# A change to a kernel

A Trainium2 kernel in raw Bass. Each change is traced through the code before it is run; then its result is given, and at the end why.

## The inputs

From the reference program:

~~~python
D_MODEL = 1024
BATCH = 1
SEQ = 256
DEPTH = 2
CHUNK = 64
Q_BLOCK = 128
P_DIM = 256
MLA_HEADS = 8
MLA_NOPE = 64
MLA_ROPE = 32
MLA_V = 64
Q_LORA = 256
KV_LORA = 256
ROPE_BASE = 10000.0
SB_HEADS = 8
SB_DIM = 64
FOX_HEADS = 16
FOX_DIM = 64
D_FF = ((-(-8 * D_MODEL // 3)) + 255) // 256 * 256
DEEPNORM_ALPHA = (2.0 * DEPTH) ** 0.25
DEEPNORM_BETA = (8.0 * DEPTH) ** -0.25
N_EVEN = (DEPTH + 1) // 2
N_ODD = DEPTH // 2
IN_A = Q_LORA + KV_LORA + MLA_ROPE
IN_B = 3 * SB_HEADS * SB_DIM
IN_C = 3 * FOX_HEADS * FOX_DIM + FOX_HEADS
MIX_A = MLA_HEADS * MLA_V + SB_HEADS * SB_DIM
MIX_C = FOX_HEADS * FOX_DIM
DEPTH_2 = 1
D_MIX = D_MODEL
RET_HEADS = 4
RET_DK = 128
RET_DV = 128
RET_CHUNK = 128
NSA_HEADS = 8
NSA_KV_GROUPS = 2
NSA_HPG = NSA_HEADS // NSA_KV_GROUPS
NSA_DH = 64
CMP_LEN = 32
CMP_STRIDE = 16
CMP_HID = 256
SEL_BLOCK = 64
SEL_TOPN = 16
WINDOW = 512
FORCED_SCORE = 1e9
ROPE_THETA = 10000.0
PEER_HEADS = 8
PEER_NKEYS = 128
PEER_TOPK = 16
PEER_DQ = 256
def setup_inputs(seed=0):
    out = dict(first_inputs(seed))
    for name, value in second_inputs(seed + 1).items():
        if name != "x":
            out[name + "_2"] = value
    return out
def setup_inputs(seed=0):
    import zlib
    import numpy as np
    out = dict(_drawn_inputs(seed))
    spreads = {}
    factors = {'a_q_norm': 8.0,
     'a_kv_norm': 8.0,
     'ple_b_gate': 8.0,
     'b_ada_2': 3.448,
     'g_norm_mix_2': 8.0,
     'pe_cmp_k_2': 8.0,
     'pe_cmp_v_2': 8.0,
     'w_cmp_k1_2': 3.569,
     'b_cmp_k1_2': 8.0,
     'w_cmp_k2_2': 3.546,
     'b_cmp_v1_2': 40.966,
     'g_norm_ffn_2': 7.647,
     'g_norm_final_2': 7.789}
    for name, (base, spread) in spreads.items():
        noise = np.random.default_rng([zlib.crc32(name.encode()), seed]).standard_normal(out[name].shape)
        drawn = base * np.exp(spread * noise) if base else spread * noise
        out[name] = __import__('jax').numpy.asarray(drawn.astype(out[name].dtype))
    for name, factor in factors.items():
        out[name] = (out[name] * factor).astype(out[name].dtype)
    return out
~~~

## The kernel

This version passes the check below. Parts that the changes do not touch are left out, as marked.

~~~python
from contextlib import ExitStack
import numpy as np
import concourse.bass as bass
from concourse import mybir
F32 = mybir.dt.float32
F32R = mybir.dt.float32r
U32 = mybir.dt.uint32
ALU = mybir.AluOpType
ACT = mybir.ActivationFunctionType
AX = mybir.AxisListType
ENG = mybir.EngineType
P = 128
S = 256
NT = S // P
D = 1024
KD = D // P
HALF = 512
F = 2816
KF = F // P
ALPHA = 4.0 ** 0.25
NH = 8
DH = 64
FOXH = 16
CHUNK = 64
NOPE, ROPE = 64, 32
QKD = NOPE + ROPE
RH, RDK = 4, 128
NCB = (S - 32) // 16 + 1
CMPH = 256
# ... lines 30 to 39 left out
KEEP = {}
# ... lines 41 to 57 left out
class Lane:
    def __init__(self, nc, engine, name):
        self.e, self.sem, self.n, self.seen = engine, nc.alloc_semaphore(f"{name}_done"), 0, {}
    def did(self, instruction):
        instruction.then_inc(self.sem, 1)
        self.n += 1
        return (self.sem, self.n)
    def wait(self, *results):
        for r in results:
            if r is None:
                continue
            sem, value = r
            if self.seen.get(id(sem), 0) < value:
                self.e.wait_ge(sem, value)
                self.seen[id(sem)] = value
def build(nc, a, out, dbg=None):
# ... lines 74 to 76 left out
    T, C, V, G = pe.e, act.e, dve.e, pool.e
    lanes = (pe, act, dve, pool)
    base = ExitStack()
    def barrier(who=lanes):
        for lane in who:
            lane.wait(*[(o.sem, o.n) for o in lanes if o.n], used_to_now())
    def release():
        barrier((act, dve, pool))
    def sb(stack, name, shape, dt=F32):
        return stack.enter_context(nc.sbuf_tensor(name, shape, dt))
    def load(engine, dst, src, name):
        sem = nc.alloc_semaphore(f"ld_{name}")
        engine.dma_start(dst, src).then_inc(sem, 16)
        return (sem, 16)
    bank = [base.enter_context(nc.psum_tensor(f"bank{i}", [P, HALF], F32))[:, :] for i in range(8)]
# ... lines 92 to 94 left out
    xh = sb(base, "xh", [P, KD, S], F32R)
    xl = sb(base, "xl", [P, KD, S], F32R)
# ... lines 97 to 103 left out
    ident = keep[:, slice(*KEEP["ident"])]
    iota = keep[:, slice(*KEEP["iota"])]
    ones = keep[:, slice(*KEEP["ones"])]
    def vcol(name, k=0, n=1):
        return vec[:, VEC[name][0] + k:VEC[name][0] + k + n]
# ... lines 109 to 114 left out
    def load_piece(slot, q):
        src = stream[bass.ds(q, 1)].rearrange("a p n -> (a p) n")
        sp.dma_start(ring[slot][:, :], src).then_inc(landed[slot], 16)
# ... lines 118 to 129 left out
    def split(q, i=None, low=V):
# ... lines 131 to 135 left out
        C.activation(wh[q % AHEAD][:, :], ring[slot][:, :], ACT.Copy).then_inc(s_high, 1)
        low.wait_ge(s_high, s + (q + 1))
        low.tensor_tensor(wl[q % AHEAD][:, :], ring[slot][:, :], wh[q % AHEAD][:, :],
                          ALU.subtract).then_inc(s_low, 1)
    def piece_ops(q, s, products):
        T.wait_ge(s_low, s + (q + 1))
        products(wh[q % AHEAD], wl[q % AHEAD]).then_inc(s_used, 1)
    def step(products, low=V):
# ... lines 144 to 150 left out
    def mm3(o, left, right, start, stop):
        T.matmul(o, left[0], right[0], start=start, stop=False, skip_group_check=True)
        T.matmul(o, left[0], right[1], start=False, stop=False, skip_group_check=True)
        return T.matmul(o, left[1], right[0], start=False, stop=stop, skip_group_check=True)
    operand = {"ready": []}
    def need_x(k):
        if operand["ready"]:
            pe.wait(operand["ready"][k // 2])
    def project(left, nk, dst, width=HALF):
        per = PIECE // width
        for k0 in range(0, nk, per):
            def products(h, l, k0=k0):
                for kk in range(min(per, nk - k0)):
                    k = k0 + kk
                    if left[0] is xh:
                        need_x(k)
                    for t in range(NT):
                        ts = slice(t * P, (t + 1) * P)
                        last = mm3(dst[t], (left[0][:, k, ts], left[1][:, k, ts]),
                                   (h[:, kk * width:(kk + 1) * width], l[:, kk * width:(kk + 1) * width]),
                                   k == 0, k == nk - 1)
                return last
            done = step(products)
        return done
    def feature_piece(dst, low=V):
        def products(h, l):
            for k in range(KD):
                need_x(k)
                last = mm3(dst, (h[:, k * P:(k + 1) * P], l[:, k * P:(k + 1) * P]),
# ... lines 180 to 190 stand in the diff
            C.dma_start(ada["tile"][n % 2][:, :], a["w_ada"][n]).then_inc(ada["sem"][n % 2], 16)
        if n >= 1:
            m = n - 1
            t = ada["tile"][m % 2]
            dve.wait((ada["sem"][m % 2], 16 * (m // 2 + 1)), ada["cond"])
            ada["done"].append(dve.did(V.tensor_tensor_reduce(
                out=t[:, :], in0=t[:, :], in1=ada["silu_c"][:, :], scale=1.0, scalar=0.0,
                op0=ALU.mult, op1=ALU.add, accum_out=mod[:, m:m + 1])))
        ada["next"] = n + 1
    def turn(src, dst_banks, ready):
        out = []
        for j in range(KD // 2):
            pe.wait(*ready[j])
            for kk in range(2):
                for t in range(NT):
                    k = 2 * j + kk
                    last = T.transpose(dst_banks[j][:, kk * S + t * P:kk * S + (t + 1) * P],
                                       src[:, t, k * P:(k + 1) * P], ident)
            out.append(pe.did(last))
# ... lines 210 to 238 stand in the diff
    uid = [0]
# ... lines 240 to 257 stand in the diff
        e = dve.did(V.tensor_scalar(var[:, :], mv[:, :, 1], 1e-5, None, ALU.add))
        r = rsqrt(rstd[:, :], var[:, :], e)
        dve.wait(r)
        normed = []
        nb = dve.did(V.scalar_tensor_tensor(nbias[:, :], mv[:, 0, 0:1], -1.0, rstd[:, 0:1], ALU.mult, ALU.mult))
        act.wait(nb)
        normed.append(act.did(C.activation(z[:, 0, :], z[:, 0, :], ACT.Identity, bias=nbias[:, 0:1], scale=rstd[:, 0:1])))
        normed.append(dve.did(V.tensor_scalar(z[:, 1, :], z[:, 1, :], mv[:, 1, 0:1], rstd[:, 1:2],
                                              ALU.subtract, ALU.mult)))
        turned = turn(z, bank[4:8], [normed] * 4)
        for t in range(NT):
            pool.wait(normed[t])
            m = pool.did(G.tensor_tensor(x[:, t, :], z[:, t, :], rows[0], ALU.mult))
            pool.wait(m)
            xd = pool.did(G.tensor_tensor(x[:, t, :], x[:, t, :], rows[1], ALU.add))
        lo = split_banks(bank[4:8], turned, lambda k: vcol(g, k), lambda k: vcol(b, k), tmp)
        return lo, xd
    def rope(dst, src, cos, sin, h, d, scope_tiles, ready, free=None):
# ... lines 276 to 282 left out
        dve.wait(*ready, free)
# ... lines 284 to 300 left out
    def deliver(j, b, done):
        src = b[:, :].rearrange("p (a t) -> p a t", a=2)
        act.wait(done)
        hi = act.did(C.activation(xh[:, 2 * j:2 * j + 2, :], src, ACT.Copy))
        dve.wait(hi)
        operand["ready"][j] = dve.did(V.tensor_tensor(xl[:, 2 * j:2 * j + 2, :], src, xh[:, 2 * j:2 * j + 2, :],
                                                      ALU.subtract))
    def softmax_heads(units, mask, scale, base, ready, before=(), own_banks=True):
        n = name("sm")
        scope = ExitStack()
# ... lines 311 to 314 left out
        sums = sb(scope, f"{n}_sum", [P, len(units), NT])
        rec = sb(scope, f"{n}_rec", [P, len(units), NT])
        masked, expd, normed, turned, moved, valued = {}, {}, {}, {}, {}, {}
        pe.wait(*ready)
        act.wait(*before)
        for st in range(len(units) + 3):
            u = st
            if u < len(units):
# ... lines 323 to 339 left out
                act.wait(mx, turned.get(u - 3))
                C.activation(pr[u % 3][:, 0:P], sc[u % 3][:, 0:P], ACT.Exp, bias=nm[:, u, 0:1],
                             accum_out=sums[:, u, 0:1])
                expd[u] = act.did(C.activation(pr[u % 3][:, P:384], sc[u % 3][:, P:384], ACT.Exp,
                                               bias=nm[:, u, 1:2], accum_out=sums[:, u, 1:2]))
# ... lines 345 to 359 left out
            if 0 <= u < len(units):
                b = bank[3 + u % 2]
                pe.wait(normed[u], moved.get(u - 2))
# ... lines 363 to 366 left out
                lane.wait(turned[u], valued.get(u - 2))
# ... lines 368 to 372 left out
            if 0 <= u < len(units):
# ... lines 374 to 376 left out
                if h % 4 == 0 and first and h >= 8:
                    pe.wait(operand["ready"][base // 2 + h // 4 - 2])
# ... lines 379 to 383 left out
    def pair_turn(dst, src, ready, banks, scale=1.0):
        done = {}
        for j in range(len(src) // 2):
            b = banks[j % len(banks)]
            pe.wait(*ready, done.get(j - len(banks)))
            for kk in range(2):
                for t in range(NT):
                    s = src[2 * j + kk](t)
                    last = T.transpose(b[0:s.shape[1], kk * S + t * P:kk * S + (t + 1) * P], s, ident)
            tr = pe.did(last)
            rows = s.shape[1]
            act.wait(tr)
            done[j] = act.did(C.activation(dst[0:rows, 2 * j:2 * j + 2, :],
                                           b[0:rows, :].rearrange("p (a t) -> p a t", a=2), ACT.Copy,
                                           scale=scale))
        return done[len(src) // 2 - 1]
    early = ExitStack()
    con = sb(early, "con", [P, EARLY["_size"]])
    def cst(nm_, lo=0, n=None):
# ... lines 403 to 405 left out
    rows = sb(layers, "rows", [P, 5, D])
    ada["tile"] = [sb(layers, f"ada{i}", [P, D]) for i in range(2)]
    ada["sem"] = [nc.alloc_semaphore(f"ada_landed{i}") for i in range(2)]
# ... lines 409 to 413 left out
    for j in range(KD // 2):
        js = slice(2 * j, 2 * j + 2)
        act.wait(ld_xt[j])
        hi = act.did(C.activation(xh[:, js, :], xt_f[:, js, :], ACT.Copy))
        dve.wait(hi)
        operand["ready"].append(dve.did(V.tensor_tensor(xl[:, js, :], xt_f[:, js, :], xh[:, js, :], ALU.subtract)))
# ... lines 420 to 423 left out
    def load_behind(used, dst, src, nm_):
        G.wait_ge(s_used, used)
        return load(G, dst, src, nm_)
    ld_con = load_behind(1, con[:, :], a["early"], "early")
    ld_x = load_behind(3, x[:, :, :], a["x_tm"], "x_tm")
    later = {}
    def debug(nm_, ap, ready):
        if dbg is not None and nm_ in dbg:
            sem = nc.alloc_semaphore(f"dbg_{nm_}")
            pool.wait(*ready)
# ... lines 434 to 448 stand in the diff
        va = sb(scope, "va", [P, NT, HALF])
        qT = sb(scope, "qa_T", [P, NH, S])
        kT = sb(scope, "ka_T", [P, NH, S])
        sqT = sb(scope, "sbq_T", [P, NH // 2, S])
        skT = sb(scope, "sbk_T", [P, NH // 2, S])
        outer2, scope = scope, ExitStack()
        cT = sb(scope, "c_t", [P, 4, S])
        ch = sb(scope, "c_h", [P, 4, S], F32R)
        cl = sb(scope, "c_l", [P, 4, S], F32R)
        cn = sb(scope, "c_n", [P, NT, HALF])
# ... lines 459 to 482 left out
        normed = []
# ... lines 484 to 489 left out
        krc = act.did(C.activation(kr_f[:, :], bank[2][0:ROPE, 0:S], ACT.Copy))
        for dst, b in ((sbq, bank[4:6]), (sbk, bank[6:8]), (sbv, bank[4:6])):
            if dst is sbv:
                pe.wait(q_out)
            y = project((xh, xl), KD, b)
            act.wait(y)
            for t in range(NT):
# ... lines 497 to 520 stand in the diff
        tk = pe.did(last)
        rd = None
        for t in range(NT):
            rd, _ = rope(kr_t[:, t:t + 1, :], bank[3][:, t * ROPE:(t + 1) * ROPE].rearrange("p (h d) -> p h d", h=1),
                         cst("cos_a", t * ROPE, ROPE), cst("sin_a", t * ROPE, ROPE), 1, ROPE, rt, [tk], rd)
        pool.wait(rd)
        for t in range(NT):
            kc = pool.did(G.tensor_copy(ka[:, t, :, NOPE:QKD], kr_t[:, t:t + 1, :].broadcast_to([P, NH, ROPE])))
        pe.wait(lo)
        y = project((ch[:, 0:2, :], cl[:, 0:2, :]), 2, bank[0:2])
# ... lines 531 to 536 stand in the diff
                         cst("cos_a", t * ROPE, ROPE), cst("sin_a", t * ROPE, ROPE), NH, ROPE, rt, [y], rd)
        pe.wait(sb_done, (act.sem, act.n))
        y = project((ch[:, 2:4, :], cl[:, 2:4, :]), 2, bank[6:8])
        act.wait(y)
        for t in range(NT):
            kn = act.did(C.activation(ka[:, t, :, 0:NOPE], bank[6 + t][:, :].rearrange("p (h d) -> p h d", h=NH), ACT.Copy))
        pe.wait(qn)
        y = project((ch[:, 2:4, :], cl[:, 2:4, :]), 2, bank[0:2])
# ... lines 545 to 547 left out
        barrier()
# ... lines 549 to 552 left out
        barrier()
        scope.close()
        scope = ExitStack()
# ... lines 556 to 562 left out
        pe.wait((act.sem, act.n), (dve.sem, dve.n), (pool.sem, pool.n))
        for h in range(NH):
# ... lines 565 to 568 left out
            zd = pe.did(T.matmul(b[:, S:384], skT[rs, h // 2, P:S], sqT[rs, h // 2, P:S], start=False,
                                 stop=False, skip_group_check=True))
            act.wait(zd)
# ... lines 572 to 577 left out
        for st in range(NH + 1):
# ... lines 579 to 604 left out
    def mixer_c():
        scope = ExitStack()
        qT = sb(scope, "foxq_T", [P, 8, S])
        kT = sb(scope, "foxk_T", [P, 8, S])
# ... lines 609 to 642 left out
        barrier()
        q1 = pair_turn(qT, [lambda t, m=m: qkv[0][:, t, m * P:(m + 1) * P] for m in range(8)], [], bank[0:4])
        k1 = pair_turn(kT, [lambda t, m=m: qkv[1][:, t, m * P:(m + 1) * P] for m in range(8)], [], bank[4:8])
        barrier()
        def heads_of(tile):
            return lambda h: tile[(h % 2) * DH:(h % 2 + 1) * DH, h // 2, :]
        q, k = heads_of(qT), heads_of(kT)
        new_operand()
        softmax_heads([(h, q(h), k(h), [qkv[2][:, s, h * DH:(h + 1) * DH] for s in range(2)],
# ... lines 652 to 658 stand in the diff
        hf = [sb(scope, f"h_full{layer}_{i}", [P, S]) for i in range(3)]
        s_silu = nc.alloc_semaphore(f"silu_done{layer}")
        s_gate = nc.alloc_semaphore(f"gate_steps{layer}")
        q0 = pos["q"]
        def tile(u, i):
            n3 = 0 if i is None else i * 3
# ... lines 665 to 667 left out
            for piece, g in ((0, ga), (1, gb)):
                if piece == 0:
                    if i is not None or u >= 3:
                        T.wait_ge(s_gate, 3 * n3 + 3 * (u - 3) + 1 if i is not None else 3 * (u - 3) + 1)
                def products(h, l, g=g):
                    for k in range(KD):
                        if i is None:
                            need_x(k)
                        last = mm3(g[:, 0:S], (h[:, k * P:(k + 1) * P], l[:, k * P:(k + 1) * P]),
                                   (xh[:, k, :], xl[:, k, :]), k == 0, k == KD - 1)
                    return last
                piece_ops(q + piece, s, products)
                split(q + piece + AHEAD, i)
                if piece == 0:
                    C.wait_ge(s_used, s + (q + 1))
                    if i is not None or u >= 3:
                        C.wait_ge(s_gate, 3 * n3 + 3 * (u - 3) + 1)
                    if i is None and u == 0:
                        act.wait(before)
                    C.activation(sg[u % 3][:, :], ga[:, 0:S], ACT.Silu).then_inc(s_silu, 1)
            V.wait_ge(s_used, s + (q + 2))
            if i is None and u == 0:
                dve.wait(before)
            V.wait_ge(s_silu, n3 + (u + 1))
            V.tensor_tensor(hf[u % 3][:, :], sg[u % 3][:, :], gb[:, 0:S], ALU.mult).then_inc(s_gate, 1)
            V.wait_ge(s_gate, 3 * n3 + (3 * u + 1))
            row = u if i is None else bass.ds(n3 + u, 1)
            hrow = hh[:, row, :] if i is None else hh[:, row, :].rearrange("p a t -> p (a t)")
            lrow = hl[:, row, :] if i is None else hl[:, row, :].rearrange("p a t -> p (a t)")
            V.tensor_copy(hrow, hf[u % 3][:, :]).then_inc(s_gate, 1)
            V.wait_ge(s_gate, 3 * n3 + (3 * u + 2))
            V.tensor_tensor(lrow, hf[u % 3][:, :], hrow, ALU.subtract).then_inc(s_gate, 1)
        for u in range(3):
            tile(u, None)
        with nc.Fori(1, KF // 3, engines=(ENG.PE, ENG.Activation, ENG.DVE)) as i:
            for u in range(3):
                tile(u, i)
# ... lines 705 to 722 stand in the diff
        pll = sb(scope, f"p_l{layer}", [P, 2, S], F32R)
        pool.wait((dve.sem, dve.n), (act.sem, act.n), (pe.sem, pe.n))
        return pf, phh, pll, load(G, pf[:, :, :], a["p_fm"][layer], f"p{layer}")
    def ple(scope, layer, last_layer, loaded, x_done):
        pf, phh, pll, ld = loaded
        u = sb(scope, f"ple_u{layer}", [P, NT, D])
        act.wait(ld)
        h = act.did(C.activation(phh[:, :, :], pf[:, :, :], ACT.Copy))
# ... lines 731 to 733 left out
        for g in range(2):
            y = project((xh, xl), KD, bank[2 * g:2 * g + 2])
            gs = slice(g * HALF, (g + 1) * HALF)
# ... lines 737 to 743 left out
        for g in range(2):
            y = project((phh, pll), 2, bank[4 + 2 * g:6 + 2 * g])
            gs = slice(g * HALF, (g + 1) * HALF)
# ... lines 747 to 751 left out
        if not last_layer:
            turned = turn(x, bank[0:4], [done[0:2], done[0:2], done[2:4], done[2:4]])
            done = [split_banks(bank[0:4], turned)]
        return done
    ada["next"] = None
    for layer, mixer in ((0, mixer_a), (1, mixer_c)):
        if layer == 1:
            pool.wait((dve.sem, dve.n))
            later["rows"] = load(G, rows[:, :, :], a["rows1"].unsqueeze(0).broadcast_to([P, 5, D]), "rows1")
# ... lines 761 to 786 stand in the diff
        ada_step()
    barrier()
    layers.close()
    mb = dve.did(V.tensor_tensor(mod[:, :], mod[:, :], vcol("b_ada", 0, 6 * KD), ALU.add))
    dve.wait(mb)
    V.scalar_tensor_tensor(gains[:, 0:KD], mod[:, KD:2 * KD], 1.0, vcol("g_mix", 0, KD), ALU.add, ALU.mult)
    gd = dve.did(V.scalar_tensor_tensor(gains[:, KD:2 * KD], mod[:, 4 * KD:5 * KD], 1.0, vcol("g_ffn", 0, KD),
                                        ALU.add, ALU.mult))
    dve.wait(gd)
    debug("mod", mod[:, :], [gd])
    def rms_operand(scope, which, x_done, banks):
# ... lines 798 to 802 left out
        tmp = sb(scope, f"{n}_tmp", [P, KD, S])
# ... lines 804 to 813 left out
        normed = [act.did(C.activation(sq[:, 0, :], x[:, 0, :], ACT.Copy, scale=rr[:, 0:1])),
                  dve.did(V.tensor_scalar(sq[:, 1, :], x[:, 1, :], rr[:, 1:2], None, ALU.mult))]
        turned = turn(sq, banks, [normed] * 4)
# ... lines 817 to 819 left out
    def row_of(row, dg, col):
        for k in range(KD):
            d_ = dve.did(V.tensor_scalar(dg[:, k, :], ident, mod[:, col + k:col + k + 1], None, ALU.mult))
        pe.wait(d_, (act.sem, act.n))
# ... lines 824 to 831 left out
    scope = ExitStack()
    rms_operand(scope, 0, [(dve.sem, dve.n)], bank[4:8])
    release()
    scope.close()
    scope = ExitStack()
# ... lines 837 to 839 left out
    inner = ExitStack()
    rtab = [sb(inner, f"rope_n{i}", [P, HALF]) for i in range(2)]
    rq = sb(inner, "rq", [P, NT, HALF])
    rk = sb(inner, "rk", [P, NT, HALF])
    rv = sb(inner, "rv", [P, NT, HALF])
    rg = sb(inner, "rg", [P, NT, HALF])
    nq = sb(inner, "nq", [P, NT, HALF])
    kdup = {n: sb(inner, f"kdup_{n}", [P, NT, 2, 2, DH]) for n in ("kc", "vc", "ks", "kw")}
    nvs = sb(inner, "nvs", [P, NT, P])
    nvw = sb(inner, "nvw", [P, NT, P])
    krot = sb(inner, "krot", [P, NT, 3, P])
    gt_f = sb(inner, "gate_f", [3 * NH, S])
    gt = sb(inner, "gate_t", [P, NT, 3 * NH])
# ... lines 853 to 858 stand in the diff
        pe.wait(freed.get(n - 3))
        y = project((xh, xl), KD, b)
        if n == 0:
            ga1, ga1_done = row_of(ga1_row, ga1_diag, 2 * KD)
        for t in range(NT):
            if kind in ("r", "n"):
                h, d = (RH, RDK) if kind == "r" else (NH, DH)
# ... lines 866 to 871 stand in the diff
    b = bank[4:6]
    pe.wait(freed[2])
    y = project((xh, xl), KD, b)
    for t in range(NT):
        rd, freed[5] = rope(krot[:, t, 0:2, :].rearrange("p a (g d) -> p (a g) d", g=2),
                            b[t][:, 0:256].rearrange("p (h d) -> p h d", h=4),
                            tab("cos_n", t, DH), tab("sin_n", t, DH), 4, DH, rtab, [y], rd)
        act.wait(freed[5])
        for dup in range(2):
            C.activation(kdup["vc"][:, t, :, dup, :], b[t][:, 256:384].rearrange("p (g d) -> p g d", g=2), ACT.Copy)
        vdone = act.did(C.activation(nvs[:, t, :], b[t][:, 384:512], ACT.Copy))
    b = [bank[0][:, 0:256], bank[1][:, 0:256]]
    pe.wait(freed[3])
    y = project((xh, xl), KD, b, 256)
    for t in range(NT):
        rd, freed[6] = rope(krot[:, t, 2:3, :].rearrange("p a (g d) -> p (a g) d", g=2),
                            b[t][:, 0:128].rearrange("p (h d) -> p h d", h=2),
                            tab("cos_n", t, DH), tab("sin_n", t, DH), 2, DH, rtab, [y], rd)
        act.wait(freed[6])
        vdone = act.did(C.activation(nvw[:, t, :], b[t][:, 128:256], ACT.Copy))
    pool.wait(rd)
    for i, n in enumerate(("kc", "ks", "kw")):
        for t in range(NT):
            for dup in range(2):
                kd = pool.did(G.tensor_copy(kdup[n][:, t, :, dup, :],
                                            krot[:, t, i, :].rearrange("p (g d) -> p g d", g=2)))
    pe.wait(vdone)
# ... lines 899 to 905 stand in the diff
    act.wait(td)
# ... lines 907 to 924 stand in the diff
        b = bank[h]
        T.matmul(b[:, 0:S], rkT[:, h, 0:P], rqT[:, h, :], start=True, stop=True, skip_group_check=True)
        z_ = pe.did(T.matmul(b[:, S:384], rkT[:, h, P:S], rqT[:, h, P:S], start=True, stop=True, skip_group_check=True))
        dve.wait(z_)
        taken[h] = dve.did(V.tensor_tensor(att[h][:, :], b[:, 0:384], cst("decay", h * 384, 384), ALU.mult))
    def retention_values():
        for h in range(RH):
            pe.wait(taken[h])
            done = pe.did(values(bank[5:7], h * RDK, RDK, att[h], [rv[:, s_, h * RDK:(h + 1) * RDK] for s_ in range(2)]))
        rst = sb(inner, "ret_st", [P, NT, RH, 6])
        rmv = sb(inner, "ret_mv", [P, NT, RH, 2])
        rvr = sb(inner, "ret_var", [P, NT * RH])
        rrs = sb(inner, "ret_rstd", [P, NT * RH])
        nh8 = sb(inner, "nh8", [P, NT * RH])
        n8 = dve.did(V.memset(nh8[:, :], -0.5))
        dve.wait(done)
        for t in range(NT):
            for h in range(RH):
                d_ = dve.did(V.bn_stats(rst[:, t, h, :], bank[5 + t][:, h * RDK:(h + 1) * RDK]))
        dve.wait(d_)
        for t in range(NT):
            for h in range(RH):
                d_ = dve.did(V.bn_aggr(rmv[:, t, h, :], rst[:, t, h, :]))
        dve.wait(d_)
        e = dve.did(V.tensor_scalar(rvr[:, :], rmv[:, :, :, 1].rearrange("p t h -> p (t h)"), 1e-6, None, ALU.add))
        pool.wait(e, n8)
        r = pool.did(G.tensor_tensor(rrs[:, :], rvr[:, :], nh8[:, :], ALU.pow))
        dve.wait(r)
        out = []
        for t in range(NT):
            for h in range(RH):
                hs = slice(h * RDK, (h + 1) * RDK)
                d_ = dve.did(V.tensor_scalar(mix[:, t, hs], bank[5 + t][:, hs], rmv[:, t, h, 0:1],
                                             rrs[:, t * RH + h:t * RH + h + 1], ALU.subtract, ALU.mult))
            dve.wait(d_)
            out.append(dve.did(V.tensor_tensor(mix[:, t, 0:HALF], mix[:, t, 0:HALF], rg[:, t, :], ALU.mult)))
        return out
    def retention_operand(gated):
        pe.wait(*gated)
# ... lines 964 to 972 left out
    shifted = sb(inner, "shifted", [P, 2, S])
    win = sb(inner, "win", [P, 16, 2, NCB])
    hid = sb(inner, "hid", [P, 2, 2, NCB])
    hidv = sb(inner, "hidv", [P, 2, 2, 4, 32])
    hrow = sb(inner, "hidden_rows", [2 * NCB, CMPH])
    kcT = sb(inner, "kcT", [P, 2, NCB])
    vblk = sb(inner, "vblk", [P, 2, 4, DH])
# ... lines 980 to 988 stand in the diff
        dve.wait(sh)
        for g in range(2):
            sv_ = shifted[:, g, :].rearrange("p (c w) -> p w c", w=16)
            for half in range(2):
# ... lines 993 to 1013 stand in the diff
        act.wait(y)
        hb = act.did(C.activation(hrow[:, :], bank[7][0:2 * NCB, 0:CMPH], ACT.Copy))
        pe.wait(hb)
# ... lines 1017 to 1022 stand in the diff
            if n == "kc":
                last = act.did(C.activation(hid[:, m, :, :], src, ACT.Gelu_apprx_tanh, bias=vcol(bias, m)))
            else:
                for g in range(2):
                    hg = act.did(C.activation(hid[:, m, g, :], src[:, g, :], ACT.Gelu_apprx_tanh, bias=vcol(bias, m)))
                act.wait(hg)
                for g in range(2):
                    last = act.did(C.activation(hidv[:, m, g, :, 0:NCB],
# ... lines 1031 to 1039 left out
        else:
            for g in range(2):
                for m in range(2):
                    v_ = T.matmul(bank[7][:, 384 + g * DH:384 + (g + 1) * DH], hidv[:, m, g, :, :].rearrange("p a c -> p (a c)"),
                                  cmp2[:, m, P:P + DH], start=(m == 0), stop=(m == 1), skip_group_check=True)
            v_ = pe.did(v_)
            act.wait(v_, z1)
            for g in range(2):
                for hh_i in range(4):
# ... lines 1049 to 1057 stand in the diff
    cmx = sb(inner, "cmp_m", [P, NT, NH])
    csm = sb(inner, "cmp_sum", [P, NT, NH])
    pcT = sb(inner, "cmp_pT", [P, 2, S])
    gsc = sb(inner, "gate_scale", [P, NT, 3, NH])
    z2 = dve.did(V.memset(pc_[:, :, :, :], 0.0))
    pe.wait(*operand["ready"][0:2], kcd, vcd)
# ... lines 1064 to 1115 left out
    units = []
    for h in range(NH):
        rows_ = slice((h % 2) * DH, (h % 2 + 1) * DH)
        for branch, kn, vt in ((1, "ks", nvs), (2, "kw", nvw)):
            units.append((h, nqT[rows_, h // 2, :], kT[kn][rows_, h // 4, :],
                          [vt[:, s_, (h // 4) * DH:(h // 4 + 1) * DH] for s_ in range(2)], None,
# ... lines 1122 to 1132 stand in the diff
    release()
    debug("x2", x[:, :, :], [xd])
    scope.close()
    scope = ExitStack()
    ga2, ga2_done = row_of(ga2, sb(scope, "ga2_diag", [P, KD, P]), 5 * KD)
    rms_operand(scope, 1, [xd], bank[4:8])
    release()
# ... lines 1140 to 1168 left out
    for st in range(2 * PH + 1):
# ... lines 1170 to 1204 left out
    def down(q, s, u, n, first=False):
        if not first:
            T.wait_ge(s_gelu, n + (u - 2))
        def products(h, l):
            for k in range(KD):
                last = mm3(bank[4 + u % 3][:, 0:S], (h[:, k * P:(k + 1) * P], l[:, k * P:(k + 1) * P]),
                           (xh[:, k, :], xl[:, k, :]), k == 0, k == KD - 1)
            return last
# ... lines 1213 to 1240 left out
    for t in range(NT):
        v0 = V16[:, t, 0:2 * PH:2, :].unsqueeze(3).broadcast_to([P, PH, TOPK, TOPK])
        v1 = V16[:, t, 1:2 * PH:2, :].unsqueeze(2).broadcast_to([P, PH, TOPK, TOPK])
        dve.wait((dve.sem, dve.n))
# ... lines 1245 to 1268 left out
    for w in range(2):
        for t in range(NT):
            pos_ = ABf[:, w, t, :, :].rearrange("p h k -> p (h k)").unsqueeze(2).broadcast_to([P, PH * TOPK, TOPK])
            idx_ = I16f[:, t, w:2 * PH:2, :].unsqueeze(2).broadcast_to([P, PH, TOPK, TOPK])
            dve.wait((dve.sem, dve.n))
# ... lines 1274 to 1286 left out
    for n_, (src, ready) in enumerate(((IJ[:, 0], picked), (IJ[:, 1], picked), (Wt, wd))):
        pe.wait(ready)
# ... lines 1289 to 1296 left out
    scope = ExitStack()
# ... lines 1298 to 1310 left out
    def route_group(u, i):
# ... lines 1312 to 1322 left out
        G.tensor_tensor(o_j[:, :, :], iota.unsqueeze(1).broadcast_to([P, TB, NE]),
                        jT[:, toks].unsqueeze(2).broadcast_to([P, TB, NE]), ALU.subtract).then_inc(s_dj, 1)
# ... lines 1325 to 1327 left out
        C.activation(o_j[:, :, :], o_j[:, :, :], ACT.Relu, scale=-1.0, bias=1.0).then_inc(s_oj, 1)
# ... lines 1329 to 1336 left out
    def copy_group(u, i):
# ... lines 1338 to 1342 left out
        C.activation(WA[:, LEAD:NE, toks], by_tile[:, LEAD:NE, :], ACT.Copy).then_inc(s_wc, 1)
# ... lines 1344 to 1367 left out
    scope = ExitStack()
# ... lines 1369 to 1383 left out
    def parts(u, n, used, s):
# ... lines 1385 to 1388 left out
        V.tensor_tensor(wal[u % 3][:, :], tile_row(u, n), wah[u % 3][:, :], ALU.subtract).then_inc(s_parts, 1)
    def up(q, s, u, n):
        T.wait_ge(s_parts, n * 2 + (2 * u + 2))
        plain = isinstance(n, int)
        def products(h, l):
            for t in range(NT):
                ts = slice(t * P, (t + 1) * P)
                for g in range(2):
                    gs = slice(g * HALF, (g + 1) * HALF)
                    last = mm3(bank[2 * g + t][:, :], (wah[u % 3][:, ts], wal[u % 3][:, ts]), (h[:, gs], l[:, gs]),
                               plain and u == 0, plain and u == NE - 1)
            return last
# ... lines 1401 to 1443 left out
    barrier()
    scope.close()
    peer.close()
    scope = ExitStack()
# ... lines 1448 to 1452 left out
    for t in range(NT):
        for g in range(2):
            gs = slice(g * HALF, (g + 1) * HALF)
# ... lines 1456 to 1459 left out
        act.wait(xd)
# ... lines 1461 to 1484 left out
        both = lambda v: v.reshape(NT, P, d).transpose(1, 0, 2).reshape(P, NT * d)
# ... lines 1486 to 1497 left out
    cn, sn = rope_table(DH)
# ... lines 1499 to 1524 left out
    def ffn(l):
        return [between(eight_tiles(g["ffn_w1"][l]), eight_tiles(g["ffn_w3"][l])), one_tile(g["ffn_w2"][l]),
                two_tiles(g["ple_w_gate"][l]), two_tiles(g["ple_w_proj"][l])]
# ... lines 1528 to 1577 left out
~~~

## The check

Each version is built for the chip and then run in the instruction-level simulator with its race detector on. The run must end, and the outputs must be finite and agree with the reference within bounds. A version can fail by a data race, a semaphore race, a deadlock, NaN or inf, wrong values, a read of memory that it has not written, or a refusal by the build. The simulator fills memory that was never written with NaN and refuses most reads of bytes that still belong to an earlier tile. The race detector takes semaphore waits and drains, with what follows from them, as order. Queue order serves between TensorE's matmuls and transposes, except in the row-tile case below; on another engine it does not order a compute instruction's write after an earlier compute instruction's read, whatever the distance. It also counts as data races, when nothing orders them, two engines on one PSUM bank and 32-partition quadrant, reads included; two matmuls from different row tiles of one tiling mode into one bank and quadrant; and two Pool instructions in which different Q7 cores both read or both write the same 16 partitions, the cores being counted from each operand's start partition. A wait on an engine's compute instruction covers its earlier compute instructions. Most reads of SBUF or PSUM bytes last written under another tensor's name are refused, padding included.

## Change 1, to the kernel above

~~~diff
--- before.py
+++ after.py
@@ -180,11 +180,11 @@
                            (xh[:, k, :], xl[:, k, :]), k == 0, k == KD - 1)
             return last
         return step(products, low)
-    ada = {"next": None, "turn": 0}
+    ada = {"next": None, "turn": 0, "every": 2}
     def ada_step():
         n = ada["next"]
         ada["turn"] += 1
-        if n is None or n > 6 * KD or ada["turn"] % 2:
+        if n is None or n > 6 * KD or not ada["every"] or ada["turn"] % ada["every"]:
             return
         if n < 6 * KD:
             act.wait(ada["done"][n - 2] if n >= 2 else None)
@@ -210,29 +210,29 @@
         return out
     def split_banks(banks, turned, gain=None, bias=None, tmp=None):
         operand["ready"] = []
-        for j in range(len(banks)):
-            if gain is None:
-                act.wait(turned[j])
-                hi = act.did(C.activation(xh[:, 2 * j:2 * j + 2, :],
-                                          banks[j][:, :].rearrange("p (a t) -> p a t", a=2), ACT.Copy))
+        highs = []
+        for j in range(len(banks) + 1):
+            if j < len(banks):
+                if gain is None:
+                    act.wait(turned[j])
+                    src = banks[j][:, :].rearrange("p (a t) -> p a t", a=2)
+                else:
+                    k = 2 * j
+                    dve.wait(turned[j])
+                    g = dve.did(V.tensor_scalar(tmp[:, k, :], banks[j][:, 0:S], gain(k), bias(k), ALU.mult, ALU.add))
+                    act.wait(g)
+                    g = act.did(C.activation(tmp[:, k + 1, :], banks[j][:, S:2 * S], ACT.Identity, bias=bias(k + 1),
+                                             scale=gain(k + 1)))
+                    act.wait(g)
+                    src = tmp[:, k:k + 2, :]
+                highs.append((act.did(C.activation(xh[:, 2 * j:2 * j + 2, :], src, ACT.Copy)), src))
+            if j > 0:
+                i = j - 1
+                hi, src = highs[i]
                 dve.wait(hi)
-                lo = dve.did(V.tensor_tensor(xl[:, 2 * j:2 * j + 2, :],
-                                             banks[j][:, :].rearrange("p (a t) -> p a t", a=2),
-                                             xh[:, 2 * j:2 * j + 2, :], ALU.subtract))
-            else:
-                k = 2 * j
-                dve.wait(turned[j])
-                g = dve.did(V.tensor_scalar(tmp[:, k, :], banks[j][:, 0:S], gain(k), bias(k), ALU.mult, ALU.add))
-                act.wait(g)
-                g = act.did(C.activation(tmp[:, k + 1, :], banks[j][:, S:2 * S], ACT.Identity, bias=bias(k + 1),
-                                         scale=gain(k + 1)))
-                act.wait(g)
-                hi = act.did(C.activation(xh[:, 2 * j:2 * j + 2, :], tmp[:, 2 * j:2 * j + 2, :], ACT.Copy))
-                dve.wait(hi)
-                lo = dve.did(V.tensor_tensor(xl[:, 2 * j:2 * j + 2, :], tmp[:, 2 * j:2 * j + 2, :],
-                                             xh[:, 2 * j:2 * j + 2, :], ALU.subtract))
-            operand["ready"].append(lo)
-        return lo
+                operand["ready"].append(dve.did(V.tensor_tensor(xl[:, 2 * i:2 * i + 2, :], src, xh[:, 2 * i:2 * i + 2, :],
+                                                                ALU.subtract)))
+        return operand["ready"][-1]
     def rsqrt(dst, src, eps_added):
         pool.wait(eps_added)
         return pool.did(G.tensor_tensor(dst, src, nhalf[:, 0:src.shape[1]], ALU.pow))
@@ -240,18 +240,22 @@
     def name(s):
         uid[0] += 1
         return f"{s}_{uid[0]}"
-    def layer_norm_into_x(z, zdone, g, b, rows, scope):
-        st = sb(scope, name("ln_stats"), [P, NT, 2, 6])
+    def residual_and_stats(z, st, g, y, scale, banks):
+        dve.wait(y)
+        gs = slice(g * HALF, (g + 1) * HALF)
+        for t in range(NT):
+            m = dve.did(V.scalar_tensor_tensor(z[:, t, gs], x[:, t, gs], scale, banks[t][:, :], ALU.mult, ALU.add))
+        dve.wait(m)
+        for t in range(NT):
+            s = dve.did(V.bn_stats(st[:, t, g, :], z[:, t, gs]))
+        return s
+    def layer_norm_into_x(z, st, stats_done, g, b, rows, scope):
         mv = sb(scope, name("ln_mv"), [P, NT, 2])
         var = sb(scope, name("ln_var"), [P, NT])
         rstd = sb(scope, name("ln_rstd"), [P, NT])
         nbias = sb(scope, name("ln_nbias"), [P, 1])
         tmp = sb(scope, name("ln_tmp"), [P, KD, S])
-        dve.wait(*zdone)
-        for t in range(NT):
-            for c in range(2):
-                s = dve.did(V.bn_stats(st[:, t, c, :], z[:, t, c * HALF:(c + 1) * HALF]))
-        dve.wait(s)
+        dve.wait(stats_done)
         for t in range(NT):
             m = dve.did(V.bn_aggr(mv[:, t, :], st[:, t, :, :].rearrange("p c s -> p (c s)")))
         dve.wait(m)
@@ -434,15 +438,6 @@
             G.dma_start(dbg[nm_], ap).then_inc(sem, 16)
             for lane in lanes:
                 lane.wait((sem, 16))
-    def residual(z, y, scale):
-        out = []
-        for g in range(2):
-            dve.wait(y[g])
-            for t in range(NT):
-                gs = slice(g * HALF, (g + 1) * HALF)
-                out.append(dve.did(V.scalar_tensor_tensor(z[:, t, gs], x[:, t, gs], scale, bank[2 * g + t][:, :],
-                                                          ALU.mult, ALU.add)))
-        return out
     def mixer_a():
         scope = ExitStack()
         sbv = sb(scope, "sb_v", [P, NT, HALF])
@@ -497,24 +492,24 @@
                 c = act.did(C.activation(dst[:, t, :], b[t][:, :], ACT.Copy))
             if dst is sbq:
                 q_out = c
+                turned = []
+                for j in range(2):
+                    pe.wait(*normed)
+                    for kk in range(2):
+                        for t in range(NT):
+                            k = 2 * j + kk
+                            last = T.transpose(bank[j][:, kk * S + t * P:kk * S + (t + 1) * P],
+                                               cn[:, t, k * P:(k + 1) * P], ident)
+                    turned.append(pe.did(last))
+                for k in range(4):
+                    dve.wait(turned[k // 2])
+                    g = dve.did(V.tensor_scalar(cT[:, k, :], bank[k // 2][:, (k % 2) * S:(k % 2 + 1) * S],
+                                                vcol("qkv_norm", k), None, ALU.mult))
+                act.wait(g)
+                h = act.did(C.activation(ch[:, :, :], cT[:, :, :], ACT.Copy))
+                dve.wait(h)
+                lo = dve.did(V.tensor_tensor(cl[:, :, :], cT[:, :, :], ch[:, :, :], ALU.subtract))
         sb_done = c
-        turned = []
-        for j in range(2):
-            pe.wait(*normed)
-            for kk in range(2):
-                for t in range(NT):
-                    k = 2 * j + kk
-                    last = T.transpose(bank[j][:, kk * S + t * P:kk * S + (t + 1) * P],
-                                       cn[:, t, k * P:(k + 1) * P], ident)
-            turned.append(pe.did(last))
-        for k in range(4):
-            dve.wait(turned[k // 2])
-            g = dve.did(V.tensor_scalar(cT[:, k, :], bank[k // 2][:, (k % 2) * S:(k % 2 + 1) * S],
-                                        vcol("qkv_norm", k), None, ALU.mult))
-        act.wait(g)
-        h = act.did(C.activation(ch[:, :, :], cT[:, :, :], ACT.Copy))
-        dve.wait(h)
-        lo = dve.did(V.tensor_tensor(cl[:, :, :], cT[:, :, :], ch[:, :, :], ALU.subtract))
         pe.wait(krc)
         for t in range(NT):
             last = T.transpose(bank[3][:, t * ROPE:(t + 1) * ROPE], kr_f[:, t * P:(t + 1) * P], ident[0:ROPE, 0:ROPE])
@@ -531,6 +526,7 @@
         act.wait(y)
         for t in range(NT):
             qn = act.did(C.activation(qa[:, t, :, 0:NOPE], bank[t][:, :].rearrange("p (h d) -> p h d", h=NH), ACT.Copy))
+        pe.wait(sb_done)
         y = project((ch[:, 0:2, :], cl[:, 0:2, :]), 2, [bank[4][:, 0:256], bank[5][:, 0:256]], 256)
         for t in range(NT):
             rd, _ = rope(qa[:, t, :, NOPE:QKD], bank[4 + t][:, 0:256].rearrange("p (h d) -> p h d", h=NH),
@@ -652,7 +648,7 @@
                         (ident[0:FOXH, h:h + 1].broadcast_to([FOXH, P]), fcum[:, :]), None, True, True)
                        for h in range(FOXH)], cst("causal"), DH ** -0.5, 0, [q1, k1, cum])
         scope.close()
-    def ffn(z, scope, layer, before):
+    def ffn(z, st, scope, layer, before):
         hh = sb(scope, f"h_high{layer}", [P, KF, S], F32R)
         hl = sb(scope, f"h_low{layer}", [P, KF, S], F32R)
         sg = [sb(scope, f"silu{layer}_{i}", [P, S]) for i in range(3)]
@@ -705,18 +701,19 @@
         for u in range(3 * (KF // 3), KF):
             tile(u, None)
         pos["q"] = q0 + 2 * KF
-        pe.wait((s_gate, 3 * KF))
+        sums = [bank[6], bank[7], bank[1], bank[4]]
         for k in range(KF):
             def products(h, l, k=k):
+                pe.wait((s_gate, 3 * max(k + 1, KF - 2)))
                 for t in range(NT):
                     ts = slice(t * P, (t + 1) * P)
                     for g in range(2):
                         gs = slice(g * HALF, (g + 1) * HALF)
-                        last = mm3(bank[2 * g + t][:, :], (hh[:, k, ts], hl[:, k, ts]), (h[:, gs], l[:, gs]),
+                        last = mm3(sums[2 * g + t][:, :], (hh[:, k, ts], hl[:, k, ts]), (h[:, gs], l[:, gs]),
                                    k == 0, k == KF - 1)
                 return last
             y = step(products)
-        return residual(z, [y, y], ALPHA)
+        return [residual_and_stats(z, st, g, y, ALPHA, sums[2 * g:2 * g + 2]) for g in range(2)][1]
     def ple_load(scope, layer):
         pf = sb(scope, f"p_f{layer}", [P, 2, S])
         phh = sb(scope, f"p_h{layer}", [P, 2, S], F32R)
@@ -761,26 +758,32 @@
         scope = ExitStack()
         mixer()
         z = sb(scope, f"z_mix{layer}", [P, NT, D])
-        y = [project((xh, xl), KD, bank[2 * g:2 * g + 2]) for g in range(2)]
+        st = sb(scope, f"stats_mix{layer}", [P, NT, 2, 6])
         dve.wait(ld_x)
-        zd = residual(z, y, ALPHA)
+        for g in range(2):
+            y = project((xh, xl), KD, bank[2 * g:2 * g + 2])
+            sd = residual_and_stats(z, st, g, y, ALPHA, bank[2 * g:2 * g + 2])
         pool.wait(later["rows"])
         dve.wait(later["rows"])
-        lo, xd = layer_norm_into_x(z, zd, f"ln1_g{layer}", f"ln1_b{layer}", (rows[:, 0, :], rows[:, 1, :]), scope)
+        lo, xd = layer_norm_into_x(z, st, sd, f"ln1_g{layer}", f"ln1_b{layer}", (rows[:, 0, :], rows[:, 1, :]), scope)
         debug(f"ln1_{layer}", x[:, :, :], [xd])
         scope.close()
         if layer == 0:
             ada["next"] = 0
             act.wait(later["c"])
             ada["cond"] = act.did(C.activation(ada["silu_c"][:, :], ada["silu_c"][:, :], ACT.Silu))
+        ada["every"] = 2
         scope = ExitStack()
         z = sb(scope, f"z{layer}", [P, NT, D])
+        st = sb(scope, f"stats{layer}", [P, NT, 2, 6])
         ple_operand = ple_load(scope, layer)
-        zd = ffn(z, scope, layer, xd)
-        lo, xd = layer_norm_into_x(z, zd, f"ln2_g{layer}", f"ln2_b{layer}", (rows[:, 2, :], rows[:, 3, :]), scope)
+        sd = ffn(z, st, scope, layer, xd)
+        lo, xd = layer_norm_into_x(z, st, sd, f"ln2_g{layer}", f"ln2_b{layer}", (rows[:, 2, :], rows[:, 3, :]), scope)
         debug(f"ln2_{layer}", x[:, :, :], [xd])
+        ada["every"] = 0
         done = ple(scope, layer, layer == 1, ple_operand, xd)
-        barrier()
+        release()
+        ada["every"] = 1
         debug(f"ple_{layer}", x[:, :, :], done)
         scope.close()
     while ada["next"] <= 6 * KD:
@@ -853,6 +856,7 @@
     def tab(nm_, t, d):
         return cst(nm_, t * d, d)
     freed = {}
+    rotated = {}
     rd = None
     for n, (dst, kind) in enumerate(((rq, "r"), (rk, "r"), (rv, None), (rg, "silu"), (nq, "n"))):
         b = bank[2 * (n % 3):2 * (n % 3) + 2]
@@ -866,6 +870,7 @@
                 rd, freed[n] = rope(dst[:, t, :].rearrange("p (h d) -> p h d", h=h),
                                     b[t][:, :].rearrange("p (h d) -> p h d", h=h),
                                     tab(f"cos_{kind}", t, d), tab(f"sin_{kind}", t, d), h, d, rtab, [y], rd)
+                rotated[n] = rd
             else:
                 act.wait(y)
                 freed[n] = act.did(C.activation(dst[:, t, :], b[t][:, :], ACT.Silu if kind else ACT.Copy))
@@ -899,7 +904,14 @@
     y = feature_piece(bank[7][:, 0:S])
     act.wait(y)
     s = act.did(C.activation(gt_f[:, :], bank[7][0:3 * NH, 0:S], ACT.Sigmoid))
-    barrier()
+    rqT = sb(inner, "rqT", [P, RH, S])
+    rkT = sb(inner, "rkT", [P, RH, S])
+    nqT = sb(inner, "nqT", [P, NH // 2, S])
+    kT = {n: sb(inner, f"kT_{n}", [P, 2, S]) for n in kdup}
+    pt1 = pair_turn(rqT, [lambda t, m=m: rq[:, t, m * P:(m + 1) * P] for m in range(4)], [rotated[0], freed[4]], bank[2:4])
+    pt2 = pair_turn(rkT, [lambda t, m=m: rk[:, t, m * P:(m + 1) * P] for m in range(4)], [rotated[1], vdone], bank[4:6])
+    pt3 = pair_turn(nqT, [lambda t, m=m: nq[:, t, m * P:(m + 1) * P] for m in range(4)], [rotated[4], pt1], bank[2:4])
+    pe.wait(s)
     for t in range(NT):
         last = T.transpose(bank[7][:, t * 32:t * 32 + 3 * NH], gt_f[:, t * P:(t + 1) * P], ident[0:3 * NH, 0:3 * NH])
     td = pe.did(last)
@@ -907,18 +919,10 @@
     for t in range(NT):
         gd = act.did(C.activation(gt[:, t, :].rearrange("p (b h) -> p b h", b=3),
                                   bank[7][:, t * 32:t * 32 + 3 * NH].rearrange("p (h b) -> p b h", b=3), ACT.Copy))
-    rqT = sb(inner, "rqT", [P, RH, S])
-    rkT = sb(inner, "rkT", [P, RH, S])
-    nqT = sb(inner, "nqT", [P, NH // 2, S])
-    kT = {n: sb(inner, f"kT_{n}", [P, 2, S]) for n in kdup}
-    pair_turn(rqT, [lambda t, m=m: rq[:, t, m * P:(m + 1) * P] for m in range(4)], [], bank[0:2])
-    pair_turn(rkT, [lambda t, m=m: rk[:, t, m * P:(m + 1) * P] for m in range(4)], [], bank[2:4])
-    pair_turn(nqT, [lambda t, m=m: nq[:, t, m * P:(m + 1) * P] for m in range(4)], [], bank[4:6])
-    barrier()
-    for i, n in enumerate(kdup):
-        pair_turn(kT[n], [lambda t, g=g, n=n: kdup[n][:, t, g, :, :].rearrange("p a d -> p (a d)") for g in range(2)],
-                  [], [bank[i]])
-    barrier()
+    for n, b in zip(("vc", "kc", "ks", "kw"), (bank[0], bank[1], bank[4], bank[5])):
+        kTd = pair_turn(kT[n], [lambda t, g=g, n=n: kdup[n][:, t, g, :, :].rearrange("p a d -> p (a d)") for g in range(2)],
+                        [vdone, freed[6], pt2] if n == "vc" else [kd], [b])
+    pe.wait(kTd, pt3)
     att = [sb(inner, f"ret_w{h}", [P, 384]) for h in range(RH)]
     taken = {}
     for h in range(RH):
@@ -980,9 +984,9 @@
     z0 = dve.did(V.memset(hidv[:, :, :, :, :], 0.0))
     z1 = dve.did(V.memset(vblk[:, :, :, :], 0.0))
     new_operand()
-    for n, pe_name, bias in (("kc", "pe_k", "b_cmp_k"), ("vc", "pe_v", "b_cmp_v")):
-        act.wait((pe.sem, pe.n), (dve.sem, dve.n))
-        V.wait_ge(act.sem, act.n)
+    whole, whole_l, wins_done = {}, {}, {}
+    for n, pe_name in (("kc", "pe_k"), ("vc", "pe_v")):
+        dve.wait((act.sem, act.n))
         V.tensor_copy(shifted[0:DH, :, :], kT[n][0:DH, :, :])
         V.memset(shifted[DH:P, :, S - 1:S], 0.0)
         sh = dve.did(V.tensor_copy(shifted[DH:P, :, 0:S - 1], kT[n][DH:P, :, 1:S]))
@@ -993,21 +997,21 @@
                 w_ = dve.did(V.tensor_tensor(
                     win[:, 8 * half:8 * half + 8, g, :], sv_[:, 0:16:2, half:half + NCB],
                     vcol(pe_name, 8 * half, 8).unsqueeze(2).broadcast_to([P, 8, NCB]), ALU.add))
-        pe.wait(w_, (act.sem, act.n))
-        whole = sb(inner, f"win_h_{n}", [P, 16, 2, NCB], F32R)
-        whole_l = sb(inner, f"win_l_{n}", [P, 16, 2, NCB], F32R)
+        whole[n] = sb(inner, f"win_h_{n}", [P, 16, 2, NCB], F32R)
+        whole_l[n] = sb(inner, f"win_l_{n}", [P, 16, 2, NCB], F32R)
         act.wait(w_)
-        hh_ = act.did(C.activation(whole[:, :, :, :], win[:, :, :, :], ACT.Copy))
+        hh_ = act.did(C.activation(whole[n][:, :, :, :], win[:, :, :, :], ACT.Copy))
         dve.wait(hh_)
-        ll_ = dve.did(V.tensor_tensor(whole_l[:, :, :, :], win[:, :, :, :], whole[:, :, :, :], ALU.subtract))
-        pe.wait(ll_)
+        wins_done[n] = dve.did(V.tensor_tensor(whole_l[n][:, :, :, :], win[:, :, :, :], whole[n][:, :, :, :], ALU.subtract))
+    for n, bias in (("kc", "b_cmp_k"), ("vc", "b_cmp_v")):
+        pe.wait(wins_done[n])
         for k0 in range(0, 16, 4):
-            def products(h, l, k0=k0):
+            def products(h, l, k0=k0, n=n):
                 for kk in range(4):
                     k = k0 + kk
                     cs = slice(kk * CMPH, (kk + 1) * CMPH)
-                    last = mm3(bank[7][0:2 * NCB, 0:CMPH], (whole[:, k, :, :].rearrange("p g c -> p (g c)"),
-                                                            whole_l[:, k, :, :].rearrange("p g c -> p (g c)")),
+                    last = mm3(bank[7][0:2 * NCB, 0:CMPH], (whole[n][:, k, :, :].rearrange("p g c -> p (g c)"),
+                                                            whole_l[n][:, k, :, :].rearrange("p g c -> p (g c)")),
                                (h[:, cs], l[:, cs]), k == 0, k == 15)
                 return last
             y = step(products)
@@ -1017,6 +1021,8 @@
         for m in range(2):
             last = T.transpose(bank[7][:, S + m * 32:S + m * 32 + 2 * NCB], hrow[:, m * P:(m + 1) * P], ident[0:2 * NCB, 0:2 * NCB])
         y = pe.did(last)
+        if n == "kc":
+            gated = retention_values()
         act.wait(y, z0, ld_cmp2)
         for m in range(2):
             src = bank[7][:, S + m * 32:S + m * 32 + 2 * NCB].rearrange("p (g c) -> p g c", g=2)
@@ -1049,9 +1055,7 @@
                     r0 = 32 * hh_i
                     vcd = act.did(C.activation(vblk[r0:r0 + 32, g, hh_i, :], bank[7][r0:r0 + 32, 384 + g * DH:384 + (g + 1) * DH],
                                                ACT.Copy))
-        if n == "kc":
-            gated = retention_values()
-        else:
+        if n == "vc":
             retention_operand(gated)
     sc_ = sb(inner, "cmp_s", [P, NT, NH, NCB])
     pc_ = sb(inner, "cmp_p", [P, NT, NH, 32])
@@ -1122,11 +1126,11 @@
                           gt[:, :, branch * NH + h], False, branch == 2))
     softmax_heads(units, cst("causal"), DH ** -0.5, 4, [], own_banks=False)
     inner.close()
-    y = [project((xh, xl), KD, bank[2 * g:2 * g + 2]) for g in range(2)]
     for g in range(2):
         gs = slice(g * HALF, (g + 1) * HALF)
-        for t in range(NT):
-            dve.wait(y[g], ga1_done)
+        y = project((xh, xl), KD, bank[2 * g:2 * g + 2])
+        for t in range(NT):
+            dve.wait(y, ga1_done)
             d_ = dve.did(V.tensor_tensor(mix[:, t, gs], bank[2 * g + t][:, :], ga1[:, gs], ALU.mult))
             dve.wait(d_)
             xd = dve.did(V.tensor_tensor(x[:, t, gs], x[:, t, gs], mix[:, t, gs], ALU.add))
~~~

### Trace

1. Hunks in order.
- `ada` gains `"every"`; `ada_step` gates on it (`ada["tile"]`, `mod`).
- `split_banks`: the `xl` subtract for j is issued one trip late (`xh`, `xl`, `tmp`, the given banks).
- `residual_and_stats` replaces `residual`; `st` is now passed in.
- `mixer_a`: the `cn` turn (banks 0, 1) moves after the `sbq` project; `pe.wait(sb_done)` is added.
- `ffn`: sums go to banks 6, 7, 1, 4, with per-k waits on `s_gate`.
- Layer loop: interleaved residual, `st` tiles, `every` set to 2, 0, 1; `barrier()` after `ple` becomes `release()`.
- Second block: `rotated`; three barriers go, `pair_turn` gets ready lists and new banks.
- Compression: both windows are built first, with `whole[n]`, `whole_l[n]`, `wins_done[n]`; `pe.wait(w_, (act.sem, act.n))` and `act.wait((pe.sem, pe.n), (dve.sem, dve.n))` go; `retention_values()` moves up.
- Last projections are interleaved with their DVE work.

2. `ada_step`. Can the tail loop spin for ever with `every` 0? `ada["every"] = 1` follows each `ple`, and `turn % 1` is 0, so `while ada["next"] <= 6 * KD` advances. Tile reuse keeps `act.wait(ada["done"][n - 2])`. Closed.

3. `split_banks`, four banks. Trip 0: ACT high 0. Trip 1: ACT high 1, DVE waits high 0 and subtracts. Trip 4: only the subtract of 3. With no gain, ACT reads bank j while DVE reads bank j-1: each subtract waits for the high of its own bank, and the next ACT read is in another bank. With gain, `src` is `tmp[:, k:k+2]`; its DVE half precedes `act.wait(g)`, and its ACT half precedes the high that DVE waits on. Each j has its own slices of `tmp`. Closed.

4. `residual_and_stats`. `dve.wait(m)` covers both z writes before `bn_stats`. The four [t, g] slices of `st` are written before `bn_aggr`, and the last DVE count, returned as `s`, covers them. Closed.

5. `mixer_a`. The turn waits `*normed`. `lo` is later than DVE's reads of banks 0 and 1, so the next project there follows them. Did `lo` formerly order ACT's `sbv` reads of banks 4:6 before the rope project there? It did, since `h` came after them on ACT; now `pe.wait(sb_done)`, on the last `sbv` copy, supplies it. The `sbv` project still has `pe.wait(q_out)`. Closed.

6. `ffn`, KF = 22. k = 0 waits 3·max(1, 20) = 60: tiles 0 to 19 complete. k = 20 waits 63, k = 21 waits 66, so each `hh`/`hl` row exists before it is read. Tiles 20 and 21 (slots 2 and 0) may still be live, while banks 1 and 4 would have to belong to slot 1. The lines naming `ga` and `gb` (665 to 667) are left out; the bank choice stays open there. Banks 6 and 7 were last read by `split_banks` of the first norm, which `need_x` waits cover.

7. `release()` after `ple`. ACT, DVE and Pool wait for everyone, so reuse of SBUF is ordered. PE does not wait. PE has waited for all of `done` in `turn(x, bank[0:4], ...)`, which frees 4:8, but banks 1 to 3 are still read by `split_banks`, and `need_x(0)` covers only the first pair. Which bank `mixer_c` writes first is in left out lines 609 to 642; not settled.

8. New `pair_turn` lists.
- `rqT` on banks 2:4: `freed[4]` is for n = 4, whose bank start is 2·(4 % 3) = 2. `rotated[0]` covers `rq`.
- `rkT` on 4:6: `vdone` follows `act.wait(freed[5])`.
- `nqT` on 2:4 waits `pt1`.
- `vc` on bank 0 waits `vdone` and `freed[6]`; `kc` on bank 1 follows the same waits. `ks` and `kw` on 4 and 5 follow `pt2`, and `kd` covers the Pool copies.
- The `att` products into banks 0 to 3 follow `pe.wait(kTd, pt3)`. `kTd` is a later ACT count than `gd`, so bank 7's gate read is covered too.
Closed.

9. Window loop on DVE. In trip `vc`, does rewriting `shifted` race the `kc` adds that read it? `dve.wait((act.sem, act.n))` names `hh_`, and ACT waited for `w_` before `hh_`. Does rewriting `win` race the `kc` subtract `ll`? `dve.wait(sh)` carries a higher DVE count than `wins_done["kc"]`, so it covers that read. `whole` tiles are separate per n, and the lambda-like `products` binds `n=n`. Closed.

10. Bank 7 across the second loop. Trip `kc`: PE fills `bank[7][0:62, 0:256]`; ACT copies to `hrow` (`hb`); `pe.wait(hb)`; PE transposes into columns 256 to 319; `retention_values()` works in banks 5 and 6; ACT runs Gelu from bank 7. Then left out lines 1031 to 1039 hold the `kc` product and the end of its branch, producing `kcd`. Trip `vc`: `pe.wait(wins_done["vc"])`, then `mm3(bank[7][0:2 * NCB, 0:CMPH], ...)`.

11. What orders the first `vc` matmul after ACT's last `kc` read of bank 7? Before the change, `pe.wait(w_, (act.sem, act.n))` at the head of trip `vc` named every ACT instruction of trip `kc`. It is deleted. `wins_done["vc"]` is a DVE count issued before the whole `kc` matmul trip, so it says nothing about `kcd`. `piece_ops` waits `s_low` for its piece; that piece was split AHEAD pieces earlier (`split(q + AHEAD)` is the pattern in `ffn`), within trip `kc`'s steps or before, hence before Gelu and `kcd`. Retention's waits on `taken[h]` are older still.

12. Does the `kc` product use bank 7? Gelu's read alone may be covered, because the product needs `hid`. The drain of the product is the exposed read. Its lines are left out; the visible layout gives the `vc` product `bank[7][:, 384 + g * DH:...]`, the transposes end at column 319, and 2·31 = 62 columns fit at 320. Bank 7 is this loop's workspace, retention holds 5 and 6, so that is the likely home, not a proven one. Disjoint columns would not help: the Trainium skill's PSUM page says TensorE writes and another engine's access to one bank and quadrant collide whatever the address. The matmul output covers partitions 0 to 61, quadrants 0 and 1.

13. Rest. The final projections use banks 0:2 then 2:4, each read after its own `y`. `retention_values` reads `rg`, written by ACT, after `dve.wait((act.sem, act.n))` in the window loop. Both close.

14. Weighing. No deadlock: each changed wait names an increment emitted earlier. No shape or first-read fault was found. Two removed PE waits lack a printed replacement: the one after `ple` (step 7), first in time but dependent on hidden bank choice, and the one before the `vc` matmuls (steps 10 to 12), where PE can write bank 7 while ACT drains the `kc` result. Both are unordered PSUM accesses. The forecast is a data race, with bank 7 as the more probable place.

Verdict before the run: it fails with a data race (chance of passing: 29 in 100).

### Result

The version failed with a data race.

~~~text
PsumBankConflict: PSUM bank conflict (core 0): Activation READ(bank7) and the earlier PE WRITE(bank7) both use PSUM bank 7, partitions 0-31, and nothing orders them: the earlier instruction is PE instruction #4578 and engine Activation is only synchronized with PE instructions through #4558.
Prior Instruction I-6600 :  PE Matmult out=[dt.float32@bank7_set:[[512, 30], [1, 256]]] in=[dt.float32r@wl0_set+512:[[1024, 128], [1, 256]], dt.float32r@win_h_vc_set+180:[[480, 128], [1, 30]]] start_tensor_calc=False stop_tensor_calc=False tile_size=(128, 32) tile_position=(0, 0) 
Current Instruction I-6572 : ACT Activation wait:S[pe_done]>=165 out=[dt.float32@kcT_set:[[30, 128], [1, 30]]] in=[dt.float32@bank7_set+384:[[512, 128], [1, 30]], 0, 1, 0] func=ActivationFunctionType.Copy  update:S[act_done]++1
~~~

## Trying a fix

Steps 11 and 12 found this: PE Matmult I-6600 writes bank 7 from `win_h_vc`, while ACT I-6572, waiting for `pe_done` 165, drains columns from 384 into `kcT`. PE needs ACT's count at the head of trip `vc`; that head precedes every `vc` write of the bank.

~~~diff
--- before.py
+++ after.py
@@ -1005,5 +1005,5 @@
         wins_done[n] = dve.did(V.tensor_tensor(whole_l[n][:, :, :, :], win[:, :, :, :], whole[n][:, :, :, :], ALU.subtract))
     for n, bias in (("kc", "b_cmp_k"), ("vc", "b_cmp_v")):
-        pe.wait(wins_done[n])
+        pe.wait(wins_done[n], (act.sem, act.n))
         for k0 in range(0, 16, 4):
             def products(h, l, k0=k0, n=n):
~~~

In trip `vc` the current `act.n` includes the last ACT copy into `kcT`, so every later write of bank 7 follows it. That copy waits only for `pe_done` 165, signalled earlier, so no cycle arises. In trip `kc` the count ends at the `vc` window's high copy, which needs no later PE work. The remaining risk is a hidden fault in the later projections or left-out lines; the `ple` release lies earlier and was not reported. Chance of passing: 88 in 100.

The patched version passed the check.

The run confirms that the ACT count closes the bank 7 conflict in the simulator; the patched version was not run on a chip. The patch cures the fault but orders more than needed: in trip `kc` PE now also waits for ACT's high copy of the `vc` window, so that copy, and the `vc` window's DVE adds that it waits for through `w_`, can no longer overlap the first `kc` matmuls. Adding the ACT count only in trip `vc` would keep that overlap.

## Why change 1 failed

Two engines on one PSUM bank and 32-partition quadrant need an order between them, whatever the columns; the check and the PSUM page of the Trainium skill both state it. Before the change, `pe.wait(w_, (act.sem, act.n))` ahead of each trip's matmuls gave that order. `pe.wait(ll_)` gave it too: `ll_` follows the `vc` trip's `hh_`, which came after the `kc` copies on ACT. Building both windows first puts `wins_done["vc"]` before those copies, so the wait on it no longer gives that order. A chip would be harmed if the two overlapped: the page reports `PSUM_COLLISION` and mostly wrong data for the reader. Not run on a chip.

The trace in hindsight. The forecast was right. Step 11 decided it, by following the deleted `(act.sem, act.n)` wait; step 12 added the bank and quadrant rule. Its guess, resting on left-out lines, that the `kc` product sits in bank 7 is confirmed by the message, at column 384 rather than the suggested 320.

False: steps 10 and 12 count 62 rows, from NCB = 31. `NCB = (S - 32) // 16 + 1` is 15 for S = 256, so `2 * NCB` is 30. The matmul output covers partitions 0 to 29, in quadrant 0 only, and the transposes end at column 317. The conflict stands, since the ACT read spans quadrant 0 too.

Also overstated: step 14's "Both are unordered PSUM accesses". Step 7 had left the one after `ple` open. For layer 1 the printed tail runs `barrier()` after the loop; only layer 0 lacks a printed replacement, and there no unordered access was shown.

Step 7's doubt about layer 0 and step 6's about banks 1 and 4 rested on left-out lines. The patched version changes neither place and passed, so it has no fault there that the checker sees.

To carry over. When a reordered loop drops a wait on an engine's count, or moves the work that a kept wait names to an earlier place, check each PSUM bank that the next trip uses against every other engine's last access to it in the previous trip, by bank and quadrant and not by columns.
